# A change to a kernel

A Trainium2 kernel in raw Bass. Each change is traced through the code before it is run; then its result is given, and at the end why.

## The inputs

From the reference program:

~~~python
D_MODEL = 1024
BATCH = 1
SEQ = 2048
DEPTH = 1
EPS = 1e-6
GLA_HEADS = 4
GLA_DK = 48
GLA_DV = 96
GLA_QK_WIDTH = GLA_HEADS * GLA_DK
GLA_WIDTH = GLA_HEADS * GLA_DV
GLA_RANK = 16
GLA_GATE_NORM = 16.0
GLA_CHUNK = 64
FOX_HEADS = 6
FOX_DH = 64
FOX_WIDTH = FOX_HEADS * FOX_DH
FOX_BLOCK = 128
MEM_LEN = 256
MEM_HEADS = 4
MEM_DH = 64
MEM_WIDTH = MEM_HEADS * MEM_DH
MIX_WIDTH = GLA_WIDTH + FOX_WIDTH + MEM_WIDTH
IN_SPLITS = (GLA_QK_WIDTH, GLA_QK_WIDTH, GLA_WIDTH, GLA_RANK, GLA_WIDTH,
             FOX_WIDTH, FOX_WIDTH, FOX_WIDTH, FOX_HEADS, FOX_WIDTH,
             MEM_WIDTH, MEM_WIDTH)
IN_COLS = sum(IN_SPLITS)
kernel_name = "hymba_gla_fox_memory_block"
_drawn_inputs = setup_inputs
def setup_inputs(seed: int = 0) -> dict:
    key = jax.random.key(seed)
    ks = jax.random.split(key, 14)
    f32 = jnp.float32
    nrm = lambda k, s: jax.random.normal(k, s, f32)
    return {
        "x": nrm(ks[0], (BATCH, SEQ, D_MODEL)),
        "mem": nrm(ks[1], (BATCH, MEM_LEN, D_MODEL)),
        "norm_g": 1.0 + 0.02 * nrm(ks[2], (DEPTH, D_MODEL)),
        "w_in": nrm(ks[3], (DEPTH, D_MODEL, IN_COLS)) * D_MODEL ** -0.5,
        "w_alpha_up": nrm(ks[4], (DEPTH, GLA_RANK, GLA_QK_WIDTH)) * GLA_RANK ** -0.5,
        "b_alpha": 0.1 * nrm(ks[5], (DEPTH, GLA_QK_WIDTH)),
        "b_forget": 2.0 + 0.5 * nrm(ks[6], (DEPTH, FOX_HEADS)),
        "gla_norm_g": 1.0 + 0.02 * nrm(ks[7], (DEPTH, GLA_DV)),
        "mem_norm_g": 1.0 + 0.02 * nrm(ks[8], (DEPTH, D_MODEL)),
        "w_mem_kv": nrm(ks[9], (DEPTH, D_MODEL, 2 * MEM_WIDTH)) * D_MODEL ** -0.5,
        "w_out": nrm(ks[10], (DEPTH, MIX_WIDTH, D_MODEL)) * MIX_WIDTH ** -0.5,
        "final_norm_g": 1.0 + 0.02 * nrm(ks[11], (D_MODEL,)),
    }
def setup_inputs(seed=0):
    import zlib
    import numpy as np
    out = dict(_drawn_inputs(seed))
    spreads = {}
    factors = {'norm_g': 3.728,
     'b_alpha': 3.483,
     'gla_norm_g': 8.0,
     'mem_norm_g': 8.0,
     'final_norm_g': 2.829}
    for name, (base, spread) in spreads.items():
        noise = np.random.default_rng([zlib.crc32(name.encode()), seed]).standard_normal(out[name].shape)
        drawn = base * np.exp(spread * noise) if base else spread * noise
        out[name] = __import__('jax').numpy.asarray(drawn.astype(out[name].dtype))
    for name, factor in factors.items():
        out[name] = (out[name] * factor).astype(out[name].dtype)
    return out
~~~

## The kernel

This version passes the check below. Parts that the changes do not touch are left out, as marked.

~~~python
import concourse.bass as bass
from concourse import mybir
from contextlib import ExitStack
F32 = mybir.dt.float32
F32R = mybir.dt.float32r
BF16 = mybir.dt.bfloat16
ALU = mybir.AluOpType
ACT = mybir.ActivationFunctionType
AX = mybir.AxisListType
P = 128
D = 1024
T = 2048
M = 256
KT = D // P
TT = T // P
EPS = 1e-6
CH = 512
NCH = T // CH
GLA_H, GLA_DK, GLA_DV, GLA_R, GLA_C, GLA_GATE = 4, 48, 96, 16, 64, 16.0
FOX_H, DH = 6, 64
MEM_H = 4
# ... lines 22 to 29 left out
HI, LO = 0, 1
PASSES = [(HI, HI), (HI, LO), (LO, HI)]
class Scratch:
    def __init__(self, nc):
        def dram(name, shape, dt):
            return nc.dram_tensor(name, shape, dt).ap()
        self.split = dram("scr_split", [NSPLIT, 2, P, T], F32)
        self.gates = dram("scr_gates", [NGATE, P, T], F32)
        self.raw = dram("scr_raw", [NRAW * P, T], F32)
        self.fox_v = dram("scr_fox_v", [FOX_H, P, TT, 2 * DH], F32)
        self.mem_k = dram("scr_mem_k", [2, 2, P, M], F32)
        self.mem_v = dram("scr_mem_v", [MEM_H, P, 2, 2 * DH], F32)
        self.lr = dram("scr_lr", [GLA_R, T], F32)
        self.gla_b = dram("scr_gla_b", [64 + GLA_DK, 2, T], F32)
# ... lines 44 to 52 stand in the diff
        self.nc.clear_and_free_semaphores(self.cleared)
        self.nc.all_engine_barrier()
    def sb(self, name, shape, dt=F32, side="left"):
        return self.ctx.enter_context(self.nc.sbuf_tensor(f"{self.tag}_{name}", shape, dt, side=side))
    def ps(self, name, shape, dt=F32):
        return self.ctx.enter_context(self.nc.psum_tensor(f"{self.tag}_{name}", shape, dt))
    def sem(self, name):
        if self.cleared is None:
            return self.ctx.enter_context(self.nc.semaphore(f"{self.tag}_{name}"))
        sem = self.nc.alloc_semaphore(f"{self.tag}_{name}")
        self.cleared.append(sem)
        return sem
class Constants:
    MADE = 9
    def __init__(self, nc, ctx):
        k = Pools(nc, ctx, "all")
        self.ident = k.sb("ident", [P, P])
        self.ident_b = k.sb("ident_b", [P, P], BF16)
        self.fox_mask = k.sb("fox_mask", [P, P], BF16)
        self.gla_mask = k.sb("gla_mask", [P, 4, P])
        self.made = k.sem("made")
# ... lines 74 to 90 left out
def memory_keys_values(nc, scr, consts, tokens, mem, mem_norm_g, w_mem_kv):
    ident = consts.ident
    MT = M // P
    KV = 2 * MEM_H * DH
    QUARTERS = 4
# ... lines 96 to 115 stand in the diff
            t, c = divmod(i, 2)
            return slice(4 * c, 4 * c + 4), slice(t * P, (t + 1) * P)
        with nc.Block() as block:
            @block.sync
            def _(sp):
                for t in range(MT):
                    sp.dma_start(x[:, t, :], mem[0, t * P:(t + 1) * P, :]).then_inc(x_loaded[t], 16)
# ... lines 123 to 126 left out
                                 ).then_inc(w_loaded[n], 16)
                tokens.first_loads(sp)
                sp.wait_ge(ev_lo, 1)
# ... lines 130 to 140 stand in the diff
                    act.wait_ge(x_loaded[t], 16)
                    if t:
                        act.wait_ge(squared, t)
                    nc.scalar.activation(sq[:, :], x[:, t, :], ACT.Square,
                                         accum_out=ss[:, t:t + 1]).then_inc(squared, 1)
                def weights_high(q):
                    act.wait_ge(w_loaded[2 * q // QUARTERS], 16)
                    ks = slice(QK * q, QK * (q + 1))
                    nc.scalar.activation(wp[HI][:, ks, :], w[:, ks, :], ACT.Copy).then_inc(w_hi, 1)
                for i in range(2 * MT):
# ... lines 151 to 155 left out
                    nc.scalar.activation(xT[HI][:, ks, cols], tps[i % 2][:, :, :], ACT.Copy).then_inc(hi_done, 1)
                tokens.squares(act, 0, 0)
                act.wait_ge(k_done, MT)
# ... lines 159 to 168 stand in the diff
                nc.vector.tensor_scalar(ms[:, :], ss[:, :], 1.0 / D, EPS, ALU.mult, ALU.add).then_inc(mean_done, 1)
                dve.wait_ge(g_loaded, 16)
                dve.wait_ge(rstd_done, 1)
                for t in range(MT):
                    dve.wait_ge(x_loaded[t], 16)
                    nc.vector.scalar_tensor_tensor(xn[:, t, :], x[:, t, :], rstd[:, t:t + 1], g[:, :],
                                                   ALU.mult, ALU.mult).then_inc(normed, 1)
                def weights_low(q):
                    dve.wait_ge(w_hi, q + 1)
                    ks = slice(QK * q, QK * (q + 1))
                    nc.vector.tensor_tensor(wp[LO][:, ks, :], w[:, ks, :], wp[HI][:, ks, :].bitcast(F32),
                                            ALU.subtract).then_inc(w_lo, 1)
                for i in range(2 * MT):
# ... lines 182 to 184 left out
                    dve.wait_ge(hi_done, i + 1)
                    ks, cols = columns(i)
                    nc.vector.tensor_tensor(xT[LO][:, ks, cols], tps[i % 2][:, :, :], xT[HI][:, ks, cols].bitcast(F32),
                                            ALU.subtract).then_inc(lo_done, 1)
                tokens.normalise(dve, 0, 0)
                dve.wait_ge(ev_hi, 1)
                nc.vector.tensor_tensor(kst[LO][:, :, :], kps[:, :, :], kst[HI][:, :, :].bitcast(F32),
# ... lines 192 to 201 stand in the diff
                pool.memset(half[:, :], -0.5).then_inc(filled, 1)
                pool.memset(tokens.half[:, :], -0.5).then_inc(filled, 1)
                pool.wait_ge(filled, 2)
                pool.wait_ge(mean_done, 1)
                nc.gpsimd.tensor_tensor(rstd[:, :], ms[:, :], half[:, :], ALU.pow).then_inc(rstd_done, 1)
                for kk in range(KT):
                    tokens.split_weights(pool, kk)
                    if kk == KT // 2 - 1:
                        tokens.rstds(pool, 0, 0)
                    if kk == KT - 2:
                        tokens.rstds(pool, 0, 1)
            @block.tensor
            def _(pe):
                pe.wait_ge(consts.made, consts.MADE)
                for i in range(2 * MT):
                    t, c = divmod(i, 2)
                    pe.wait_ge(normed, t + 1)
                    if i >= 2:
                        pe.wait_ge(lo_done, i - 1)
                    for j in range(4):
                        kk = 4 * c + j
                        mm = nc.tensor.transpose(tps[c][:, j, :], xn[:, t, kk * P:(kk + 1) * P], ident[:, :])
                    mm.then_inc(transposed, 1)
                pe.wait_ge(lo_done, 2 * MT)
                for i in range(MT):
                    for kk in range(KT):
                        pe.wait_ge(w_lo, kk // QK + 1)
                        for n, (a, b) in enumerate(PASSES):
                            mm = nc.tensor.matmul(kps[:, i, :], wp[a][:, kk, i * P:(i + 1) * P], xT[b][:, kk, :],
                                                  start=(kk == 0 and n == 0), stop=(kk == KT - 1 and n == 2))
                    mm.then_inc(k_done, 1)
                tokens.transposes(pe, 0, 0, first=True)
                for t in range(MT):
                    for kk in range(KT):
                        for n, (a, b) in enumerate(PASSES):
# ... lines 237 to 243 stand in the diff
        self.nc, self.scr, self.ident, self.norm_g, self.w_tok = nc, scr, ident, norm_g, w_tok
        self.x_t = x[0].rearrange("(t p) d -> t p d", p=P)
        k, r = Pools(nc, ctx, "tok"), Pools(nc, ctx_steps, "tok")
        self.g = r.sb("g", [P, D], side="right")
        self.xin = opening.raw_weights
        self.xn = r.sb("xn", [P, D], side="right")
        self.ssq, self.mean, self.rstd, self.half = (r.sb(n, [P, 1], side="right") for n in ("ssq", "mean", "rstd", "half"))
# ... lines 251 to 265 stand in the diff
            if t == 0:
                sp.dma_start(self.g[:, :], self.norm_g[0].partition_broadcast(P)).then_inc(self.g_loaded, 16)
        for kk in range(KT):
            if kk >= self.RAW:
                sp.wait_ge(self.w_lo, kk - self.RAW + 1)
            sp.dma_start(self.w_raw[kk % self.RAW][:, :], self.w_tok[:, kk, :]
                         ).then_inc(self.w_loaded[kk % self.RAW], 16)
    def split_weights(self, pool, kk):
        raw, hi = self.w_raw[kk % self.RAW], self.w[HI][:, kk, :]
        pool.wait_ge(self.w_loaded[kk % self.RAW], 16 * (kk // self.RAW + 1))
        pool.tensor_scalar(hi, raw[:, :], 1.0, 1.0, ALU.mult, ALU.mult).then_inc(self.w_hi, 1)
        pool.wait_ge(self.w_hi, kk + 1)
        pool.tensor_tensor(self.w[LO][:, kk, :], raw[:, :], hi.bitcast(F32), ALU.subtract).then_inc(self.w_lo, 1)
# ... lines 279 to 284 left out
    def rstds(self, pool, h, s):
        t = 2 * h + s
        pool.wait_ge(self.mean_done, t + 1)
        pool.wait_ge(self.normed, t)
        pool.tensor_tensor(self.rstd[:, :], self.mean[:, :], self.half[:, :], ALU.pow).then_inc(self.rstd_done, 1)
    def normalise(self, dve, h, s):
        t = 2 * h + s
        dve.wait_ge(self.squared, t + 1)
        dve.tensor_scalar(self.mean[:, :], self.ssq[:, :], 1.0 / D, EPS, ALU.mult, ALU.add).then_inc(self.mean_done, 1)
# ... lines 294 to 296 left out
        dve.scalar_tensor_tensor(self.xn[:, :], self.xin[s][:, :], self.rstd[:, :], self.g[:, :],
                                 ALU.mult, ALU.mult).then_inc(self.normed, 1)
    def transposes(self, pe, h, s, first=False):
        t = 2 * h + s
        pe.wait_ge(self.normed, t + 1)
        for c in range(2):
            if not first:
                pe.wait_ge(self.lo_done, 2 * t - 1 + c)
# ... lines 305 to 308 left out
    def high_part(self, act, h, s):
        t = 2 * h + s
        for c in range(2):
            act.wait_ge(self.transposed, 2 * t + c + 1)
            act.activation(self.slot[s][HI][:, 4 * c:4 * c + 4, :], self.tps[c][:, :, :], ACT.Copy
                           ).then_inc(self.hi_done, 1)
    def low_part(self, dve, h, s):
        t = 2 * h + s
        for c in range(2):
            dve.wait_ge(self.hi_done, 2 * t + c + 1)
            dve.tensor_tensor(self.slot[s][LO][:, 4 * c:4 * c + 4, :], self.tps[c][:, :, :],
                              self.slot[s][HI][:, 4 * c:4 * c + 4, :].bitcast(F32), ALU.subtract
                              ).then_inc(self.lo_done, 1)
def project_tokens(nc, scr, tk, hT, fglr, w_cols):
    V = FOX_H * DH
# ... lines 324 to 335 stand in the diff
            with eng.Fori(1, TT // 2 - 1) as h:
                for s in range(2):
                    step(h, s, True, True)
            step(TT // 2 - 1, 0, True, False)
            step(TT // 2 - 1, 1, False, False)
        with nc.Block() as block:
            @block.sync
            def _(sp):
                def store(t, s):
                    sp.wait_ge(v_lo, t + 1)
                    sp.dma_start(scr.fox_v[:, :, bass.ds(t, 1), :].rearrange("h p a c -> p h (a c)"),
                                 vst[s][:, :, :, :].rearrange("p h a c -> p h (a c)").bitcast(F32)).then_inc(v_stored[s], 16)
                def step(h, s, _, more):
                    t = 2 * h + s
                    if more:
# ... lines 351 to 367 stand in the diff
                    t = 2 * h + s
                    act.wait_ge(tk.hi_done, 2 * t + 2)
# ... lines 370 to 375 stand in the diff
                    if one_more:
                        act.wait_ge(multiplied, t)
                        act.wait_ge(kept_hi, t)
                        act.wait_ge(kept_lo, t)
                        tk.high_part(nc.scalar, h + s, 1 - s)
                    if two_more:
                        tk.squares(nc.scalar, h + 1, s)
# ... lines 383 to 389 stand in the diff
            @block.vector
            def _(dve):
                def step(h, s, one_more, two_more):
                    t = 2 * h + s
                    if one_more:
                        tk.low_part(nc.vector, h + s, 1 - s)
                    if two_more:
                        tk.normalise(nc.vector, h + 1, s)
                    dve.wait_ge(v_hi, t + 1)
                    nc.vector.tensor_copy(fglr[:, bass.ds(t, 1), :].rearrange("p a c -> p (a c)"),
# ... lines 400 to 405 stand in the diff
                def keep_low(h, s):
                    t = 2 * h + s
                    pool.wait_ge(tk.lo_done, 2 * t + 2)
                    pool.sem_inc(pool_goes, 1)
                    nc.gpsimd.tensor_copy(hT[LO][:, :, bass.ds(t * P, P)], slot[s][LO][:, :, :].bitcast(F32)
                                          ).then_inc(kept_lo, 1)
                keep_low(0, 0)
                def step(h, s, one_more, two_more):
                    if two_more:
                        tk.rstds(nc.gpsimd, h + 1, s)
                    if one_more:
# ... lines 417 to 422 stand in the diff
                    t = 2 * h + s
                    if one_more:
                        tk.transposes(nc.tensor, h + s, 1 - s)
                    pe.wait_ge(tk.lo_done, 2 * t + 2)
                    if isinstance(h, int) and h == 0:
                        pe.wait_ge(tk.w_lo, KT)
                    else:
                        pe.wait_ge(v_lo, t - 1)
                    for kk in range(KT):
                        for n, (a, b) in enumerate(PASSES):
                            mm = nc.tensor.matmul(mps[s][:, 0:TOK_C], slot[s][a][:, kk, :], w[b][:, kk, :],
# ... lines 434 to 439 stand in the diff
    UNITS = NCOL * NCH
    G0 = 34
    STEPS = T // P
    M0 = 71
    TURNS = MEM_H * NCH
# ... lines 445 to 448 left out
    def sends(cls, u):
        return 2 if cls.KINDS[u // NCH] == "split" else 1
# ... lines 451 to 461 left out
def columns_and_linear_attention(nc, scr, ident, gla_mask, opening, tk, hT, fglr, w_cols, b_forget, w_alpha_up, b_alpha,
# ... lines 463 to 473 left out
    Z_UNITS = {10 + 2 * g: g for g in range(NCH)}
    LR_UNIT, CLEAR_UNIT = 7, 24
    gs = 1.0 / GLA_GATE
    QT, MB = CH // P, M // P
    MSCALE = DH ** -0.5
    turns = [(2 * r + e, g) for r in range(MEM_H // 2) for g in range(NCH) for e in range(2)]
# ... lines 480 to 486 stand in the diff
        bup = [k.sb(f"bup{p}", [KR, 1]) for p in range(PAIRS)]
        gn = k.sb("gn", [P, 3])
# ... lines 489 to 495 stand in the diff
            rT, a_full = kr.sb("rT", [FGLR, T]), kr.sb("a", [FOX_H, T])
            parts = [kr.sb(f"part{i}", [FOX_H, T], F32R) for i in (HI, LO)]
            rps = kr.ps("rps", [P, T])
        f, a = rT[0:FOX_H, :], a_full[:, :]
        decay_ctx = ExitStack()
        with decay_ctx:
            kz = Pools(nc, decay_ctx, "decay")
# ... lines 503 to 505 left out
        with gla_ctx:
            kg = Pools(nc, gla_ctx, "gla")
# ... lines 508 to 517 left out
            kps, aps, ops, ots = (kg.ps(n, [P, CH]) for n in ("kps", "aps", "ops", "ots"))
            kvps = [kg.ps(f"kvps{e}", [P, CH]) for e in range(2)]
        mka, mkb, mv = ([k.sb(f"m{n}{h}", sh, F32R) for h in range(MEM_H)] for n, sh in (
            ("ka", [P, M]), ("kb", [P, M]), ("v", [P, M // P, 2 * DH])))
        mq = [k.sb(f"mq{s}", [P, CH], F32R) for s in range(2)]
        prob = [k.sb(f"prob{s}", [P, QT, M]) for s in range(2)]
        mgate, low, o = k.sb("mgate", [P, CH]), k.sb("low", [P, CH]), k.sb("o", [P, CH])
        pT = [[k.sb(f"pT{j}{i}", [P, CH], F32R) for i in (HI, LO)] for j in range(MB)]
        om = k.sb("om", [P, CH])
# ... lines 527 to 535 stand in the diff
            k.sem, ("pads w_loaded gn_loaded lr_loaded kept z_done z_abs z_min z_exp z_ln la_done b_done "
                    "b_stored cleared").split())
        (in_loaded0, in_loaded1, v_loaded0, v_loaded1, gate_loaded0, gate_loaded1, tail_done, ep_done, em_done, ee_done, vT_done, v_copied,
         qd_done, qpad_done, k_decayed, prep_done, kT_done, attn_done, kv_done, o_done, oT_done, k_copied, masked,
         state_done, squared, ms_done, rstd_done, on_done, gate_ready, mixed, mix_stored0,
         mix_stored1) = map(
            k.sem, ("in_loaded0 in_loaded1 v_loaded0 v_loaded1 gate_loaded0 gate_loaded1 tail_done ep_done em_done ee_done vT_done v_copied "
                    "qd_done qpad_done k_decayed prep_done kT_done attn_done kv_done o_done oT_done k_copied masked "
                    "state_done squared ms_done rstd_done on_done gate_ready mixed mix_stored0 "
                    "mix_stored1").split())
        (kv_loaded0, kv_loaded1, mq_loaded0, mq_loaded1, m_filled, m_scored, m_reduced, m_maxed, m_expd, m_inverted,
         m_normed, m_transposed, m_pt_hi, m_pt_lo, m_weighed, m_low, m_added, m_gate_loaded, m_gated) = map(
            k.sem, ("kv_loaded0 kv_loaded1 mq_loaded0 mq_loaded1 m_filled m_scored m_reduced m_maxed m_expd m_inverted "
# ... lines 549 to 553 left out
        cols_loaded, stored, m_stored = tk.cols_loaded, opening.stored, opening.memory_stored
# ... lines 555 to 559 left out
        with nc.Block() as block:
            @block.sync
            def _(sp):
                def load_inputs(n):
# ... lines 564 to 567 left out
                    else:
                        sp.wait_ge(cleared, CLEARS)
                        sp.wait_ge(b_stored, 16 * NCH)
                        for parity in range(2):
                            sp.wait_ge(stored[parity], CU.sent_before(4 * 6 + parity))
# ... lines 573 to 583 left out
                def load_gate(n):
                    if n >= 2:
                        sp.wait_ge(mixed, n - 1)
                    if n % NCH == 0:
                        last = NCH * (NRAW + 2) + n // NCH
                        sp.wait_ge(stored[last % 2], CU.sent_before(last + 2))
# ... lines 590 to 640 left out
                def open_first_head(n):
                    def send(dst, src):
                        sp.dma_start(dst.bitcast(F32), src).then_inc(opening.loaded, 16)
                    def split(tile, part):
                        return scr.split[tile, part, half(0), 0:CH]
# ... lines 646 to 729 left out
            def _(pe):
# ... lines 731 to 839 left out
                mm.then_inc(rows_t, 1)
                for u in range(CU.UNITS):
# ... lines 842 to 865 left out
                        memory_scores(t)
                    if c == 0:
# ... lines 868 to 876 stand in the diff
            @block.scalar
            def _(act):
# ... lines 879 to 898 left out
                def copy_values(n):
# ... lines 900 to 902 left out
                    nc.scalar.activation(vt[:, :], ots[:, 0:GV], ACT.Copy).then_inc(v_copied, 1)
                def copy_keys(n):
# ... lines 905 to 907 left out
                    nc.scalar.activation(kt[:, :], kps[:, 0:PAIRS * KR], ACT.Copy).then_inc(k_copied, 1)
# ... lines 909 to 917 left out
                def evacuate(u):
                    j, c = divmod(u, NCH)
                    s = u % 2
# ... lines 921 to 933 stand in the diff
                    if t >= 2:
                        act.wait_ge(m_added, t - 1)
                    nc.scalar.activation(low[half(e), :], mops[t % 2][half(1 - e), :], ACT.Copy).then_inc(m_low, 1)
                def memory_high(t):
                    for j in range(MB):
# ... lines 939 to 941 left out
                        nc.scalar.activation(pT[j][HI][:, :], mtps[j][:, :], ACT.Copy).then_inc(m_pt_hi, 1)
# ... lines 943 to 955 left out
                act.wait_ge(rows_t, 1)
                nc.scalar.activation(rT[:, :], rps[0:FGLR, :], ACT.Copy).then_inc(rows_copied, 1)
                act.wait_ge(dve_rows, 1)
                nc.scalar.activation(a, f, ACT.Abs).then_inc(act_rows, 1)
                act.wait_ge(act_rows, 1)
                nc.scalar.activation(a, a, ACT.Exp, scale=-1.0).then_inc(act_rows, 1)
                act.wait_ge(act_rows, 2)
                nc.scalar.activation(a, a, ACT.Ln, bias=1.0).then_inc(act_rows, 1)
# ... lines 964 to 987 left out
            def _(dve):
# ... lines 989 to 1017 left out
                def decayed_queries(n):
# ... lines 1019 to 1021 left out
                    nc.vector.scalar_tensor_tensor(qd[n % 2][:, :, :], q[n % 2][:, :, :], GLA_DK ** -0.5, ep[:, :, :],
                                                   ALU.mult, ALU.mult).then_inc(qd_done, 1)
# ... lines 1024 to 1026 left out
                    else:
                        dve.wait_ge(cleared, CLEARS)
# ... lines 1029 to 1031 left out
                def mask(n):
# ... lines 1033 to 1035 left out
                    nc.vector.tensor_tensor(am[:, :], aps[:, :], gla_mask[:, :, :].rearrange("p h t -> p (h t)"),
                                            ALU.mult).then_inc(masked, 1)
                def normalise(n):
                    dve.wait_ge(squared, GLA_H * (n + 1))
                    nc.vector.tensor_scalar(ms[:, :], ss[:, :], 1.0 / GLA_DV, EPS, ALU.mult, ALU.add).then_inc(ms_done, 1)
# ... lines 1041 to 1045 left out
                def advance_states(n):
# ... lines 1047 to 1050 left out
                    for e in range(2):
                        m = 2 * n + e
                        for p in range(PAIRS):
                            if m:
                                dve.wait_ge(state_done, 2 * PAIRS * (m - 1) + 2 * p + 2)
                            for h in range(2):
                                rows = slice(HB * h, HB * h + GLA_DK)
                                cols = slice(h * GLA_DV, (h + 1) * GLA_DV)
                                nc.vector.scalar_tensor_tensor(
# ... lines 1060 to 1062 left out
                                    ALU.mult, ALU.add).then_inc(state_done, 1)
                def gated(n):
# ... lines 1065 to 1068 left out
                    nc.vector.tensor_tensor(mx[n % 2][:, :, :], ots[:, 0:3 * P].rearrange("p (j t) -> p j t", t=P),
                                            gate[n % 2][:, :, :], ALU.mult).then_inc(mixed, 1)
                def evacuate(u):
                    j, c = divmod(u, NCH)
                    s = u % 2
                    if CU.KINDS[j] == "split":
# ... lines 1075 to 1087 stand in the diff
                    if t >= 2:
                        dve.wait_ge(m_gated, t // 2)
                    nc.vector.tensor_tensor(o[half(e), :], mops[t % 2][half(e), :], low[half(e), :], ALU.add
                                            ).then_inc(m_added, 1)
                def memory_low_part(t, j):
                    dve.wait_ge(m_pt_hi, MB * t + j + 1)
                    nc.vector.tensor_tensor(pT[j][LO][:, :], mtps[j][:, :], pT[j][HI][:, :].bitcast(F32), ALU.subtract
                                            ).then_inc(m_pt_lo, 1)
                def memory_maxima(t, n):
                    dve.wait_ge(m_scored, 2 * t + n + 1)
                    tiles = slice(2 * n, 2 * n + 2)
                    nc.vector.tensor_reduce(mx2[:, tiles], sps[n][:, :].rearrange("p (i c) -> p i c", c=M), AX.X, ALU.max
# ... lines 1100 to 1108 left out
                def forget_sums():
                    dve.wait_ge(act_rows, 3)
                    nc.vector.scalar_tensor_tensor(f, f, 0.0, a, ALU.min, ALU.subtract).then_inc(dve_rows, 1)
# ... lines 1112 to 1115 left out
                dve.wait_ge(rows_copied, 1)
                dve.wait_ge(bias_loaded, 16)
# ... lines 1118 to 1152 left out
            def _(pool):
                def split(j):
                    s = j % 2
                    pool.wait_ge(cols_loaded[s], 16 * (j // 2 + 1))
                    if j >= 2:
                        pool.wait_ge(projected, NCH * (j - 1))
                    nc.gpsimd.tensor_scalar(w[s][HI][:, :, :], w_raw[s][:, :, :], 1.0, 1.0, ALU.mult, ALU.mult
                                            ).then_inc(w_hi, 1)
                    pool.wait_ge(w_hi, j + 1)
                    nc.gpsimd.tensor_tensor(w[s][LO][:, :, :], w_raw[s][:, :, :], w[s][HI][:, :, :].bitcast(F32),
                                            ALU.subtract).then_inc(w_lo, 1)
# ... lines 1164 to 1189 left out
                def clear_tiles():
# ... lines 1191 to 1195 left out
                    for r in range(RING):
                        for p in range(PAIRS):
                            pool.memset(S[r][p][:, :], 0.0).then_inc(cleared, 1)
# ... lines 1199 to 1203 left out
                def gates(n):
# ... lines 1205 to 1207 left out
                    for j in range(3):
                        nc.gpsimd.tensor_scalar(gate[n % 2][:, j, :], gate[n % 2][:, j, :], gn[:, j:j + 1], 1.0,
                                                ALU.mult, ALU.mult).then_inc(gate_ready, 1)
                def decayed_keys(n):
# ... lines 1212 to 1215 left out
                    nc.gpsimd.tensor_tensor(kd[:, :, :], kk_[n % 2][:, :, :], em[:, :, :], ALU.mult).then_inc(k_decayed, 1)
                    pool.wait_ge(ee_done, n + 1)
                    nc.gpsimd.tensor_tensor(kte[:, :, :], kk_[n % 2][:, :, :], ee[:, :, :], ALU.mult).then_inc(k_decayed, 1)
# ... lines 1219 to 1225 left out
                def fill_opening():
                    pool.wait_ge(w_lo, NCOL)
# ... lines 1228 to 1232 left out
                    pool.memset(kb[DH:DH + 4, :].bitcast(F32), 1.0).then_inc(opening.filled, 1)
                    pool.wait_ge(opening.filled, 2)
                def clear_keys():
# ... lines 1236 to 1238 left out
                    for h in range(MEM_H):
                        pool.memset(mkb[h][half(1), :].bitcast(F32), 0.0).then_inc(m_filled, 1)
                    pool.wait_ge(m_filled, MEM_H)
                def memory_norm(t):
                    pool.wait_ge(m_inverted, t + 1)
                    for i in range(QT):
                        nc.gpsimd.tensor_scalar(prob[t % 2][:, i, :], prob[t % 2][:, i, :], rinv[t % 2][:, i:i + 1], 1.0,
                                                ALU.mult, ALU.mult).then_inc(m_normed, 1)
                def memory_output(n):
                    pool.wait_ge(m_gate_loaded, 16 * (n + 1))
                    pool.wait_ge(m_added, 2 * (n + 1))
# ... lines 1250 to 1256 stand in the diff
                    pool.memset(wup[p][:, :], 0.0).then_inc(pads, 1)
                    pool.memset(bup[p][:, :], 0.0).then_inc(pads, 1)
                pool.memset(minus_half[:, :], -0.5)
                forget_rows()
                reset_marks()
                for u in range(CU.UNITS):
                    j, c = divmod(u, NCH)
                    if c == 0 and j >= 1 and j + 1 < NCOL:
                        split(j + 1)
# ... lines 1266 to 1287 left out
class Ring:
    def __init__(self, it, per):
        self.it, self.per = it, per
    def at(self, n):
        return self.it * self.per + n
class Opening:
    TILES = ("qa", "qb", "ka", "kb", "v")
    LOADS = 9
    def __init__(self, nc, ctx):
        k = Pools(nc, ctx, "open")
        base = nc.sbuf_base
        self.tile = k.sb("tile", [P, len(self.TILES), CH], F32R)
        self.zeroed, self.filled, self.loaded = k.sem("zeroed"), k.sem("filled"), k.sem("loaded")
        self.raw_weights = [nc.alloc_sbuf_tensor_at(f"open_raw{s}", [P, D], F32, offset=base + 4 * D * s) for s in range(2)]
        self.stored, self.memory_stored = [k.sem(f"stored{s}") for s in range(2)], k.sem("memory_stored")
    def part(self, name):
        return self.tile[:, self.TILES.index(name), :]
    def values(self):
        return self.part("v").rearrange("p (b c) -> p b c", c=2 * DH)
class Head:
    def __init__(self, nc, ctx, scr, e, opening=None):
        self.scr, self.e, self.opening = scr, e, opening
        k = Pools(nc, ctx, f"fox{e}")
        self.n0 = 0 if opening is None else 1
        self.base = nc.sbuf_base
        self.tiles = {n: k.sb(n, [P, T - CH * self.n0], F32R) for n in ("qa", "qb", "ka", "kb")}
        self.v = k.sb("v", [P, TT - 4 * self.n0, 2 * DH], F32R)
        self.zeroed, self.filled = k.sem("zeroed"), k.sem("filled")
        self.loaded = [k.sem("loaded")] if opening is None else (
            [opening.loaded] + [k.sem(f"loaded{g}") for g in range(1, NCH)])
# ... lines 1318 to 1321 left out
    def values(self, c0, n=1):
# ... lines 1323 to 1328 left out
        zeroed, filled, before = self.zeroed, self.filled, c0 - self.n0
# ... lines 1330 to 1364 left out
def forgetting_attention(nc, scr, ident, ident_b, mask, opening, first, weights_out):
# ... lines 1366 to 1380 left out
    ctx = ExitStack()
    with ctx:
# ... lines 1383 to 1398 left out
        tps = [k.ps(f"tps{b}", [P, CH]) for b in range(3)]
# ... lines 1400 to 1406 left out
        gate_loaded, stored = (gate_loaded0, gate_loaded1), weights_out.heads_stored
# ... lines 1408 to 1429 left out
        with nc.Block() as block:
# ... lines 1431 to 1657 left out
            def _(pool):
# ... lines 1659 to 1665 left out
                def round_(r, last):
                    G = Ring(r, n_turns)
                    def diagonals(t):
                        parts, sums = rparts[t % 2], rinv[t % 2]
# ... lines 1670 to 1705 left out
class OutWeights:
    OWN = 3
    ORDER = [4 * g + a for g in reversed(range(NCH)) for a in range(TT // NCH)]
    def __init__(self, nc, ctx, scr, w_out, final_norm_g):
        self.nc, self.scr, self.w_out, self.final_norm_g = nc, scr, w_out, final_norm_g
        k = Pools(nc, ctx, "outw")
        self.g = k.sb("g", [P, D])
        self.raw = [k.sb(f"raw{s}", [P, D]) for s in range(self.OWN)]
        self.mix_raw = [k.sb(f"mix{s}", [P, MIX_T, P]) for s in range(2)]
        self.loaded, self.g_loaded = [k.sem(f"loaded{kk}") for kk in range(MIX_T)], k.sem("g_loaded")
        self.mix_loaded = [k.sem(f"mix_loaded{s}") for s in range(2)]
        self.heads_stored = [k.sem(f"heads_stored{s}") for s in range(2)]
# ... lines 1718 to 1725 left out
        for kk in range(self.OWN):
# ... lines 1727 to 1729 left out
def project_out(nc, out, x, weights, head_stores):
# ... lines 1731 to 1733 left out
    ORDER, w_raw, mix_raw, g = weights.ORDER, weights.raw, weights.mix_raw, weights.g
    LAST = TT - 1
    ctx = ExitStack()
    with ctx:
# ... lines 1738 to 1740 left out
        xin, y, o = ([k.sb(f"{n}{s}", [P, D]) for s in range(2)] for n in ("x", "y", "o"))
# ... lines 1742 to 1749 left out
        x_loaded, stored = (x_loaded0, x_loaded1), (stored0, stored1)
        def parts(n):
# ... lines 1752 to 1855 left out
def hymba_block(nc, out, x, mem, norm_g, w_cols, w_tok, w_alpha_up, b_alpha, b_forget, gla_norm_g, mem_norm_g,
                w_mem_kv, w_out, final_norm_g):
    scr = Scratch(nc)
    ctx = ExitStack()
    with ctx:
# ... lines 1861 to 1864 left out
        with h_ctx:
            steps_ctx = ExitStack()
            with steps_ctx:
                tokens = TokenStage(nc, h_ctx, steps_ctx, scr, ident, x, norm_g, w_tok, opening)
                memory_keys_values(nc, scr, consts, tokens, mem, mem_norm_g, w_mem_kv)
                kh = Pools(nc, h_ctx, "h")
                hT = [kh.sb(f"T{i}", [P, KT, T], F32R) for i in (HI, LO)]
# ... lines 1872 to 1908 left out
~~~

## The check

Each version is built for the chip and then run in the instruction-level simulator with its race detector on. The run must end, and the outputs must be finite and agree with the reference within bounds. A version can fail by a data race, a semaphore race, a deadlock, NaN or inf, wrong values, a read of memory that it has not written, or a refusal by the build. The simulator fills memory that was never written with NaN and refuses most reads of bytes that still belong to an earlier tile. The race detector takes semaphore waits and drains, with what follows from them, as order. Queue order serves between TensorE's matmuls and transposes, except in the row-tile case below; on another engine it does not order a compute instruction's write after an earlier compute instruction's read, whatever the distance. It also counts as data races, when nothing orders them, two engines on one PSUM bank and 32-partition quadrant, reads included; two matmuls from different row tiles of one tiling mode into one bank and quadrant; and two Pool instructions in which different Q7 cores both read or both write the same 16 partitions, the cores being counted from each operand's start partition. A wait on an engine's compute instruction covers its earlier compute instructions. Most reads of SBUF or PSUM bytes last written under another tensor's name are refused, padding included.

## Change 1, to the kernel above

~~~diff
--- before.py
+++ after.py
@@ -44,9 +44,9 @@
         self.crow = dram("scr_crow", [4, FOX_H, T], F32)
         self.mix = dram("scr_mix", [TT, P, MIX_T, P], F32)
 class Pools:
-    def __init__(self, nc, ctx, tag, clears=False):
+    def __init__(self, nc, ctx, tag, clears=False, cleared=None):
         self.nc, self.ctx, self.tag = nc, ctx, tag
-        self.cleared = [] if clears else None
+        self.cleared = [] if clears else cleared
         if clears:
             ctx.callback(self.clear)
     def clear(self):
@@ -96,20 +96,19 @@
     QK = KT // QUARTERS
     ctx = ExitStack()
     with ctx:
-        k = Pools(nc, ctx, "mem", clears=True)
+        k = Pools(nc, ctx, "mem", cleared=tokens.cleared)
         x, g, xn, sq = k.sb("x", [P, MT, D]), k.sb("g", [P, D]), k.sb("xn", [P, MT, D]), k.sb("sq", [P, D])
         xT = [k.sb(f"xT{i}", [P, KT, M], F32R) for i in (HI, LO)]
         w = k.sb("w", [P, KT, KV])
         wp = [k.sb(f"w{i}", [P, KT, KV], F32R) for i in (HI, LO)]
         kst = [k.sb(f"k{i}", [P, MT, M], F32R) for i in (HI, LO)]
-        vst = k.sb("v", [P, MT, MEM_H, 2, DH], F32R)
         ss, ms, rstd, half = (k.sb(n, [P, MT]) for n in ("ss", "ms", "rstd", "half"))
         tps = [k.ps(f"tps{i}", [P, 4, P]) for i in range(2)]
-        kps, vps = k.ps("kps", [P, MT, M]), k.ps("vps", [P, MT, M])
+        kps, vps = k.ps("kps", [P, MT, M]), tokens.vps
         x_loaded0, x_loaded1, g_loaded, w_loaded0, w_loaded1, filled, squared, mean_done, rstd_done, normed = map(
             k.sem, "x_loaded0 x_loaded1 g_loaded w_loaded0 w_loaded1 filled squared mean_done rstd_done normed".split())
-        transposed, hi_done, lo_done, w_hi, w_lo, k_done, v_done, ev_hi, ev_lo, stored = map(
-            k.sem, "transposed hi_done lo_done w_hi w_lo k_done v_done ev_hi ev_lo stored".split())
+        transposed, hi_done, lo_done, w_hi, w_lo, k_done, ev_hi, ev_lo, stored = map(
+            k.sem, "transposed hi_done lo_done w_hi w_lo k_done ev_hi ev_lo stored".split())
         x_loaded, w_loaded = (x_loaded0, x_loaded1), (w_loaded0, w_loaded1)
         half_k = KT // 2
         def columns(i):
@@ -130,11 +129,7 @@
                 for i in range(MT):
                     for part in (HI, LO):
                         sp.dma_start(scr.mem_k[i, part], kst[part][:, i, :].bitcast(F32)).then_inc(stored, 16)
-                for t in range(MT):
-                    sp.wait_ge(ev_lo, t + 2)
-                    sp.dma_start(scr.mem_v[:, :, t, :].rearrange("h p c -> p h c"),
-                                 vst[:, t, :, :, :].rearrange("p h a c -> p h (a c)").bitcast(F32)).then_inc(stored, 16)
-                sp.wait_ge(stored, 16 * 3 * MT)
+                sp.wait_ge(stored, 16 * 2 * MT)
             @block.scalar
             def _(act):
                 for t in range(MT):
@@ -159,10 +154,6 @@
                 nc.scalar.activation(kst[HI][:, :, :], kps[:, :, :], ACT.Copy).then_inc(ev_hi, 1)
                 tokens.high_part(act, 0, 0)
                 tokens.squares(act, 0, 1)
-                act.wait_ge(v_done, MT)
-                for t in range(MT):
-                    nc.scalar.activation(vst[:, t, :, HI, :], vps[:, t, :].rearrange("p (h c) -> p h c", c=DH),
-                                         ACT.Copy).then_inc(ev_hi, 1)
             @block.vector
             def _(dve):
                 dve.wait_ge(squared, MT)
@@ -192,10 +183,6 @@
                                         ALU.subtract).then_inc(ev_lo, 1)
                 tokens.low_part(dve, 0, 0)
                 tokens.normalise(dve, 0, 1)
-                dve.wait_ge(ev_hi, 1 + MT)
-                for t in range(MT):
-                    nc.vector.tensor_tensor(vst[:, t, :, LO, :], vps[:, t, :].rearrange("p (h c) -> p h c", c=DH),
-                                            vst[:, t, :, HI, :].bitcast(F32), ALU.subtract).then_inc(ev_lo, 1)
             @block.gpsimd
             def _(pool):
                 consts.make(pool)
@@ -237,7 +224,7 @@
                             mm = nc.tensor.matmul(vps[:, t, :], xT[a][:, kk, t * P:(t + 1) * P],
                                                   wp[b][:, kk, M:2 * M],
                                                   start=(kk == 0 and n == 0), stop=(kk == KT - 1 and n == 2))
-                    mm.then_inc(v_done, 1)
+                    mm.then_inc(tokens.memory_values, 1)
 class TokenStage:
     RAW = 4
     def __init__(self, nc, ctx, ctx_steps, scr, ident, x, norm_g, w_tok, opening):
@@ -251,15 +238,24 @@
         self.w_raw = [r.sb(f"wraw{s}", [P, TOK_C], side="right") for s in range(self.RAW)]
         self.w = [r.sb(f"w{i}", [P, KT, TOK_C], F32R, side="right") for i in (HI, LO)]
         self.slot = [[k.sb(f"slot{s}{i}", [P, KT, P], F32R) for i in (HI, LO)] for s in range(2)]
+        self.tps = [k.ps(f"tps{c}", [P, 4, P]) for c in range(2)]
         self.cols_loaded = [k.sem(f"cols_loaded{s}") for s in range(2)]
+        self.v_stored = [k.sem(f"v_stored{s}") for s in range(2)]
+        self.w_col_hi, self.w_col_lo, self.projected = k.sem("w_col_hi"), k.sem("w_col_lo"), k.sem("projected")
         k = Pools(nc, ctx_steps, "tok", clears=True)
-        self.tps = [k.ps(f"tps{c}", [P, 4, P]) for c in range(2)]
+        self.cleared = k.cleared
+        self.vps = k.ps("vps", [P, M // P, M])
+        self.memory_values, self.memory_hi, self.memory_lo = k.sem("memory_values"), k.sem("memory_hi"), k.sem("memory_lo")
         self.junk = k.ps("junk", [P, 2 * CH])
         (self.g_loaded, self.w_hi, self.w_lo, self.squared, self.mean_done, self.rstd_done, self.normed,
          self.transposed, self.hi_done, self.lo_done) = map(
             k.sem, "g_loaded w_hi w_lo squared mean_done rstd_done normed transposed hi_done lo_done".split())
         self.x_loaded = [k.sem(f"x_loaded{s}") for s in range(2)]
         self.w_loaded = [k.sem(f"w_loaded{s}") for s in range(self.RAW)]
+    def raw_column(self, s):
+        return self.xin[s][:, :].rearrange("p (k c) -> p k c", c=P)
+    def column_bank(self, s):
+        return self.tps[s][:, :, :].rearrange("p a c -> p (a c)")
     def first_loads(self, sp):
         for t in range(2):
             sp.dma_start(self.xin[t][:, :], self.x_t[t]).then_inc(self.x_loaded[t], 16)
@@ -324,12 +320,14 @@
     slot, w = tk.slot, tk.w
     ctx = ExitStack()
     with ctx:
-        k = Pools(nc, ctx, "tok2", clears=True)
+        k = Pools(nc, ctx, "tok2", cleared=tk.cleared)
         vst = [k.sb(f"vst{s}", [P, FOX_H, 2, DH], F32R) for s in range(2)]
         mps = [k.ps(f"mps{s}", [P, CH]) for s in range(2)]
-        (kept_hi, kept_lo, multiplied, v_hi, v_lo, v_stored0, v_stored1, pool_goes, act_goes) = map(
-            k.sem, "kept_hi kept_lo multiplied v_hi v_lo v_stored0 v_stored1 pool_goes act_goes".split())
-        v_stored = (v_stored0, v_stored1)
+        (kept_hi, kept_lo, multiplied, v_hi, v_lo, pool_goes, act_goes) = map(
+            k.sem, "kept_hi kept_lo multiplied v_hi v_lo pool_goes act_goes".split())
+        v_stored, MT = tk.v_stored, M // P
+        def memory_values(t):
+            return tk.vps[:, t, :].rearrange("p (h c) -> p h c", c=DH), vst[t][:, 0:MEM_H, :, :]
         def steps(eng, step):
             for t in (0, 1):
                 step(0, t, True, True)
@@ -351,17 +349,19 @@
                         sp.wait_ge(tk.normed, t + 1)
                         sp.dma_start(tk.xin[s][:, :], tk.x_t[bass.ds(t + 2, 1)].rearrange("a p d -> (a p) d")
                                      ).then_inc(tk.x_loaded[s], 16)
+                    if isinstance(h, int) and h == 0:
+                        sp.wait_ge(tk.memory_lo, s + 1)
+                        sp.dma_start(scr.mem_v[:, :, s, :].rearrange("h p c -> p h c"),
+                                     vst[s][:, 0:MEM_H, :, :].rearrange("p h a c -> p h (a c)").bitcast(F32)
+                                     ).then_inc(v_stored[s], 16)
+                    if isinstance(h, int) and h == TT // 2 - 1:
+                        sp.wait_ge(tk.normed, t + 1)
+                        sp.dma_start(tk.xin[s][:, :], w_cols[s].rearrange("p k c -> p (k c)")
+                                     ).then_inc(tk.cols_loaded[s], 16)
                     if not (isinstance(h, int) and t == 0):
                         store(t - 1, 1 - s)
                 steps(sp, step)
-                for s in range(2):
-                    if s:
-                        sp.wait_ge(tk.normed, TT)
-                    sp.dma_start(tk.xin[s][:, :], w_cols[s].rearrange("p k c -> p (k c)")
-                                 ).then_inc(tk.cols_loaded[s], 16)
                 store(TT - 1, 1)
-                for s in range(2):
-                    sp.wait_ge(v_stored[s], 16 * TT // 2)
             @block.scalar
             def _(act):
                 def keep_high(h, s):
@@ -370,6 +370,10 @@
                     act.sem_inc(act_goes, 1)
                     nc.scalar.activation(hT[HI][:, :, bass.ds(t * P, P)], slot[s][HI][:, :, :].bitcast(F32), ACT.Copy
                                          ).then_inc(kept_hi, 1)
+                for t in range(MT):
+                    values, parts = memory_values(t)
+                    act.wait_ge(tk.memory_values, t + 1)
+                    nc.scalar.activation(parts[:, :, HI, :], values, ACT.Copy).then_inc(tk.memory_hi, 1)
                 keep_high(0, 0)
                 def step(h, s, one_more, two_more):
                     t = 2 * h + s
@@ -383,7 +387,7 @@
                     if one_more:
                         keep_high(h + s, 1 - s)
                     act.wait_ge(multiplied, t + 1)
-                    act.wait_ge(v_stored[s], 16 * h)
+                    act.wait_ge(v_stored[s], 16 * (h + 1))
                     nc.scalar.activation(vst[s][:, :, HI, :], mps[s][:, 0:V].rearrange("p (h c) -> p h c", c=DH),
                                          ACT.Copy).then_inc(v_hi, 1)
                 steps(act, step)
@@ -400,6 +404,11 @@
                                           mps[s][:, V:TOK_C])
                     nc.vector.tensor_tensor(vst[s][:, :, LO, :], mps[s][:, 0:V].rearrange("p (h c) -> p h c", c=DH),
                                             vst[s][:, :, HI, :].bitcast(F32), ALU.subtract).then_inc(v_lo, 1)
+                for t in range(MT):
+                    values, parts = memory_values(t)
+                    dve.wait_ge(tk.memory_hi, t + 1)
+                    nc.vector.tensor_tensor(parts[:, :, LO, :], values, parts[:, :, HI, :].bitcast(F32), ALU.subtract
+                                            ).then_inc(tk.memory_lo, 1)
                 steps(dve, step)
             @block.gpsimd
             def _(pool):
@@ -417,6 +426,14 @@
                         keep_low(h + s, 1 - s)
                 steps(pool, step)
                 pool.wait_ge(kept_lo, TT)
+                pool.wait_ge(kept_hi, TT - 1)
+                pool.wait_ge(multiplied, TT - 1)
+                pool.wait_ge(tk.cols_loaded[0], 16)
+                nc.gpsimd.tensor_scalar(slot[0][HI][:, :, :], tk.raw_column(0), 1.0, 1.0, ALU.mult, ALU.mult
+                                        ).then_inc(tk.w_col_hi, 1)
+                pool.wait_ge(tk.w_col_hi, 1)
+                nc.gpsimd.tensor_tensor(slot[0][LO][:, :, :], tk.raw_column(0), slot[0][HI][:, :, :].bitcast(F32),
+                                        ALU.subtract).then_inc(tk.w_col_lo, 1)
             @block.tensor
             def _(pe):
                 def step(h, s, one_more, _):
@@ -434,6 +451,14 @@
                                                   start=(kk == 0 and n == 0), stop=(kk == KT - 1 and n == 2))
                     mm.then_inc(multiplied, 1)
                 steps(pe, step)
+                pe.wait_ge(kept_hi, NCH)
+                pe.wait_ge(kept_lo, NCH)
+                pe.wait_ge(tk.w_col_lo, 1)
+                for kk in range(KT):
+                    for n, (a, b) in enumerate(PASSES):
+                        mm = nc.tensor.matmul(tk.column_bank(0), slot[0][a][:, kk, :], hT[b][:, kk, 0:CH],
+                                              start=(kk == 0 and n == 0), stop=(kk == KT - 1 and n == 2))
+                mm.then_inc(tk.projected, 1)
 class ColumnUnits:
     KINDS = ["raw"] * NRAW + ["gate"] * NGATE + ["split"] * NSPLIT
     FIRST_SPLIT = NRAW + NGATE
@@ -480,7 +505,7 @@
     ctx = ExitStack()
     with ctx:
         k = Pools(nc, ctx, "cg")
-        w_raw = [tile[:, :].rearrange("p (k c) -> p k c", c=P) for tile in tk.xin]
+        w_raw = [tk.raw_column(s) for s in range(2)]
         w = tk.slot
         stage = [[k.sb(f"stage{s}{i}", [P, CH]) for i in (HI, LO)] for s in range(2)]
         wup = [k.sb(f"wup{p}", [GLA_R, KR]) for p in range(PAIRS)]
@@ -489,7 +514,7 @@
         bf = k.sb("bf", [FOX_H, 1])
         dec = [k.sb(f"dec{s}", [KR, PAIRS, P // GLA_C]) for s in range(2)]
         ss, ms, rstd, minus_half = (k.sb(n, [P, GLA_H]) for n in ("ss", "ms", "rstd", "minus_half"))
-        cps = [k.ps(f"cps{s}", [P, CH]) for s in range(2)]
+        cps = [tk.column_bank(s) for s in range(2)]
         rows_ctx = ExitStack()
         with rows_ctx:
             kr = Pools(nc, rows_ctx, "rows")
@@ -527,9 +552,10 @@
         mx2 = k.sb("mx2", [P, QT])
         nm, rsum, rinv = ([k.sb(f"{n}{s}", [P, QT]) for s in range(2)] for n in ("nm", "rsum", "rinv"))
         sps, mtps, mops = ([k.ps(f"{n}{s}", [P, CH]) for s in range(2)] for n in ("sps", "mtps", "mops"))
-        (w_hi, w_lo, projected, hi_done, evacuated, bias_loaded, rows_t, rows_copied, act_rows,
+        w_hi, w_lo, projected, v_stored = tk.w_col_hi, tk.w_col_lo, tk.projected, tk.v_stored
+        (hi_done, evacuated, bias_loaded, rows_t, rows_copied, act_rows,
          dve_rows, pool_rows, rows_stored) = map(
-            k.sem, ("w_hi w_lo projected hi_done evacuated bias_loaded rows_t rows_copied act_rows "
+            k.sem, ("hi_done evacuated bias_loaded rows_t rows_copied act_rows "
                     "dve_rows pool_rows rows_stored").split())
         (pads, w_loaded, gn_loaded, lr_loaded, kept, z_done, z_abs, z_min, z_exp, z_ln, la_done, b_done,
          b_stored, cleared) = map(
@@ -868,9 +894,11 @@
                         pe.wait_ge(w_lo, j + 1)
                     if u >= 2:
                         pe.wait_ge(evacuated, u - 1)
+                    if u == 0:
+                        continue
                     for kk in range(KT):
                         for r, (a_, b_) in enumerate(PASSES):
-                            mm = nc.tensor.matmul(cps[u % 2][:, :], w[j % 2][a_][:, kk, :],
+                            mm = nc.tensor.matmul(cps[u % 2], w[j % 2][a_][:, kk, :],
                                                   hT[b_][:, kk, c * CH:(c + 1) * CH],
                                                   start=(kk == 0 and r == 0), stop=(kk == KT - 1 and r == 2))
                     mm.then_inc(projected, 1)
@@ -921,13 +949,13 @@
                     if CU.KINDS[j] == "split":
                         act.wait_ge(projected, u + 1)
                         act.wait_ge(stored[s], CU.sent_before(u))
-                        nc.scalar.activation(stage[s][HI][:, :].bitcast(F32R), cps[s][:, :], ACT.Copy).then_inc(hi_done, 1)
+                        nc.scalar.activation(stage[s][HI][:, :].bitcast(F32R), cps[s], ACT.Copy).then_inc(hi_done, 1)
                     elif CU.KINDS[j] == "gate":
                         act.wait_ge(projected, u + 1)
                         act.wait_ge(stored[s], CU.sent_before(u))
                         if c == 0:
                             act.wait_ge(evacuated, u)
-                        nc.scalar.activation(stage[s][HI][:, :], cps[s][:, :], ACT.Silu).then_inc(evacuated, 1)
+                        nc.scalar.activation(stage[s][HI][:, :], cps[s], ACT.Silu).then_inc(evacuated, 1)
                 def memory_low(t):
                     e = turns[t][0] % 2
                     act.wait_ge(m_weighed, t + 1)
@@ -1075,13 +1103,16 @@
                         dve.wait_ge(hi_done, u - NCH * CU.FIRST_SPLIT + 1)
                         if c == 0:
                             dve.wait_ge(evacuated, u)
-                        nc.vector.tensor_tensor(stage[s][LO][:, :].bitcast(F32R), cps[s][:, :], stage[s][HI][:, :],
+                        nc.vector.tensor_tensor(stage[s][LO][:, :].bitcast(F32R), cps[s], stage[s][HI][:, :],
                                                 ALU.subtract).then_inc(evacuated, 1)
                     elif CU.KINDS[j] == "raw":
                         dve.wait_ge(projected, u + 1)
                         if u >= 2:
                             dve.wait_ge(stored[s], CU.sent_before(u))
-                        nc.vector.tensor_copy(stage[s][HI][:, :], cps[s][:, :]).then_inc(evacuated, 1)
+                        else:
+                            for i in range(2):
+                                dve.wait_ge(v_stored[i], 16 * (TT // 2 + 1))
+                        nc.vector.tensor_copy(stage[s][HI][:, :], cps[s]).then_inc(evacuated, 1)
                 def memory_add(t):
                     e = turns[t][0] % 2
                     dve.wait_ge(m_low, t + 1)
@@ -1250,7 +1281,6 @@
                     if n:
                         pool.wait_ge(m_stored, 16 * n)
                     nc.gpsimd.tensor_tensor(om[:, :], o[:, :], mgate[:, :], ALU.mult).then_inc(m_gated, 1)
-                split(0)
                 pool.dma_start(bf[:, :], b_forget.rearrange("a h -> h a")).then_inc(bias_loaded, 16)
                 split(1)
                 for p in range(PAIRS):
~~~

### Trace

1. The hunks, in order.
 - `Pools` gains a `cleared` list passed in by the caller.
 - `memory_keys_values` shares `tokens.cleared`, drops its `vst`, `v_done`, value evacuation and mem_v stores, and takes `vps` from `tokens`. Its last SP wait becomes `16 * 2 * MT`, and the value matmuls increment `tokens.memory_values`.
 - `TokenStage` moves `tps` to the longer context, adds `v_stored`, `w_col_hi`, `w_col_lo`, `projected`, `vps` and three memory semaphores, and adds two view helpers.
 - `project_tokens` evacuates `vps` through `vst[t][:, 0:MEM_H]` on ACT and DVE, stores mem_v from SP, and loads `w_cols[0]` and `w_cols[1]` in the last two steps. Pool splits column 0 into `slot[0]`, and PE runs unit 0 into `tps[0]`.
 - The column stage uses `tps` as `cps`, skips unit 0 on PE, drops `split(0)`, and adds `v_stored` waits on DVE.

2. PSUM space. While the memory stage runs, the token side holds `tps` 2 banks, `vps` 1 (2 x 256 x 4 = 2048 bytes) and `junk` 2. The memory stage holds `tps` 2 and `kps` 1, which makes 8. The token stage holds 5 + `mps` 2 = 7. The column stage holds `tps` 2 and `sps`, `mtps`, `mops` 6, which makes 8 before the local groups. The group previously held `cps` 2 in the same place, so the replacement adds none. `rps` and the gla pool sit beside that list in scopes opened earlier, and the printed scopes replace two banks by two.

3. Semaphore counts of the memory stage. `stored` now gets MT x 2 = 4 DMAs of 16, so 64 = `16 * 2 * MT`. Removing `act.wait_ge(v_done, MT)` and `dve.wait_ge(ev_hi, 1 + MT)` removes two waits. The first kept ACT's reads of the value bank behind all value matmuls. The second kept DVE's reads behind both ACT reads. Their replacements need tracing.

4. The new ACT code in `project_tokens`: `act.wait_ge(tk.memory_values, t + 1)`, then `nc.scalar.activation(parts[:, :, HI, :], values, ACT.Copy).then_inc(tk.memory_hi, 1)`, for t = 0 and 1. The new DVE code: `dve.wait_ge(tk.memory_hi, t + 1)`, then a `tensor_tensor` that takes `values` from PSUM.
 By hand:
 - ACT t=0 passes at memory_values 1, reads `vps[:, 0, :]`, and sets memory_hi to 1 on completion.
 - ACT t=1 passes at memory_values 2 and reads `vps[:, 1, :]`. It waits for nothing from DVE.
 - DVE t=0 passes at memory_hi 1 and reads `vps[:, 0, :]`.
 So is DVE t=0 ordered against ACT t=1? memory_hi 1 says only that ACT t=0 finished. ACT's next wait concerns PE alone. Nothing in either direction orders the two.

5. Do those two reads share a bank? `self.vps = k.ps("vps", [P, M // P, M])` is [128, 2, 256] fp32, exactly 2048 bytes per partition, following the two whole-bank `tps` tiles. Columns 0-255 and 256-511 lie in one 2 KiB bank, and both reads span partitions 0-127, so all four quadrants. The Trainium skill's PSUM page says that two engines on one bank and quadrant collide, reads against reads and disjoint columns included, and that the hardware does not arbitrate. The check counts this as a data race. The old code avoided it: DVE waited for ev_hi 3, after both ACT reads. This is a finding.

6. A second suspicion in the same place: ACT t=0 waits for memory_values 1 only, while PE may still be writing t=1 into that bank. Those matmuls belong to the preceding `nc.Block`, and the order rests on what the end of a Block does, which is not printed. The same unknown covers Pool's `keep_low(0, 0)` writing `hT[LO]` over freed memory-stage tiles. Left undecided; step 5 does not depend on it, because both of its engines act inside one Block.

7. `vst` reuse. SP waits `tk.memory_lo >= s + 1` and sends mem_v with +16 on `v_stored[s]`. ACT's step waits `16 * (h + 1)`: at h=0 that is 16, the memory store; at h=3 it is 64, memory plus three stores; at h=7 it is 128. The next increment on that semaphore waits for v_lo, which follows the ACT wait, so no foreign increment meets it. At the end each has 1 + 8 stores, 144 = `16 * (TT // 2 + 1)`, as DVE's new wait in unit 0 and 1 demands.

8. Weight loads. SP's step h=7, s=0 (t=14) waits normed 15 before overwriting `xin[0]`, and s=1 waits normed 16. Both are produced by DVE in steps h=6, so SP does not block itself. ACT's squares of those tiles precede, through squared, mean and rstd.

9. Pool's early split. Readers of `slot[0]` for tile 14 are PE (multiplied 15), ACT (kept_hi 15) and Pool (kept_lo 16), all waited for. DVE's low part of tile 14 precedes multiplied 15 through lo_done 30. `cols_loaded[0]` 16 covers the raw data. The second Pool instruction waits `w_col_hi` 1 before reading HI. Both operands are SBUF, legal for Pool.

10. PE's unit 0 writes `tps[0]`. Its last readers are the tile 15 parts, and PE's last step has waited `tk.lo_done, 32`, with hi_done before it. The kept waits of 4 cover hT columns 0-511, four tiles of 128. `projected` becomes 1, so unit 1 brings it to 2 as DVE expects. `continue` skips only the unit's own matmuls and increment, because `mm.then_inc(projected, 1)` ends the loop body. `split(1)` waits `w_hi` 2, which is 1 from the early split plus its own.

11. Weighing. The slot, bank and counter bookkeeping of steps 7 to 10 closes. The DVE read of value tile 0 against the ACT read of value tile 1 is unordered on every schedule, and it comes at the opening of `project_tokens`, before any output. The forecast is that the race detector reports a PSUM bank conflict on `vps` between ScalarE and VectorE.

Verdict before the run: it fails with a data race (chance of passing: 5 in 100).

### Result

The version failed with a data race.

~~~text
PsumBankConflict: PSUM bank conflict (core 0): DVE READ(tok_vps) and the earlier Activation READ(tok_vps) both use PSUM bank 2, partitions 0-31, and nothing orders them: the earlier instruction is Activation instruction #17 and engine DVE is only synchronized with Activation instructions through #16.
Prior Instruction I-454 : ACT Activation wait:S[tok_memory_values]>=2 out=[dt.float32r@tok2_vst1_set:[[768, 128], [128, 4], [1, 64]]] in=[dt.float32@tok_vps_set+256:[[512, 128], [1, 256]], 0, 1, 0] func=ActivationFunctionType.Copy  update:S[tok_memory_hi]++1
Current Instruction I-590 : DVE TensorTensor wait:S[tok_memory_hi]>=1 out=[dt.float32r@tok2_vst0_set+64:[[768, 128], [128, 4], [1, 64]]] in=[dt.float32@tok_vps_set:[[512, 128], [1, 256]], dt.float32@tok2_vst0_set:[[768, 128], [128, 4], [1, 64]]] op=AluOpType.subtract  update:S[tok_memory_lo]++1
~~~

## Trying a fix

Step 5 found this fault. I-454 is ScalarE's read of `vps` tile 1 and I-590 is VectorE's read of tile 0, in bank 2. The `memory_hi` wait for 1 covers Activation only through #16. VectorE must wait for `MT`, as the old `ev_hi` wait did.

~~~diff
--- before.py
+++ after.py
@@ -407,5 +407,5 @@
                 for t in range(MT):
                     values, parts = memory_values(t)
-                    dve.wait_ge(tk.memory_hi, t + 1)
+                    dve.wait_ge(tk.memory_hi, MT)
                     nc.vector.tensor_tensor(parts[:, :, LO, :], values, parts[:, :, HI, :].bitcast(F32), ALU.subtract
                                             ).then_inc(tk.memory_lo, 1)
~~~

Both ScalarE reads of `vps` now finish before VectorE's first, and ScalarE never reads `vps` again. No cycle arises, because ScalarE reaches its second read by waiting on `memory_values` alone. No count or space changes. The remaining risk is a later fault that this early one hid: the `vst` stores left in flight into the column stage, the early split of column 0, or left-out users of the shared semaphores. The printed counts close, so passing is likely. Chance of passing: 86 in 100.

The patched version passed the check.

The run confirms the cause: with `dve.wait_ge(tk.memory_hi, MT)` the check passes, though the patched version was not run on a chip. The patch cures the fault and adds no more order than one bank needs. It gives up only the overlap of VectorE's first subtraction with ScalarE's second copy, and keeps the rest of the change. The order could also be made the other way, with ScalarE's second copy waiting for `memory_lo` 1 and VectorE keeping its wait of `t + 1`; that version was not run.

## Why change 1 failed

The rule that decides the case is in the Trainium skill's PSUM page and in the check: two engines are kept apart by bank and quadrant, reads included. The kernel before the change was protected by `dve.wait_ge(ev_hi, 1 + MT)`.

A chip would be harmed too when the reads overlap: the page measured ScalarE-read against VectorE-read raising `PSUM_COLLISION`, mostly with wrong data. This kernel was not run on one.

The trace in hindsight. The trace's forecast was right, and by the real cause. Steps 4 and 5 decided it and hold: the first by running both t = 0 and t = 1 and finding no order between DVE's read and ACT's second, the second by placing both halves in one bank. The recounts hold: 64 for `stored`, 144 for `v_stored`, `lo_done` 30 and 32, `w_col_hi` 2. Step 2 is loose on one point: `rps` and the gla tiles do not come on top of its 8 banks, because the printed indentation closes their scopes before `sps`, `mtps` and `mops` are allocated.

Step 6 left a doubt resting on the unprinted end of a Block: ACT reading tile 0 while PE may still write tile 1. The patched version keeps ACT's `t + 1` wait and passed, so the check accepts that order. The closures of steps 7 to 10 agree with that pass.

To carry over. When an evacuation moves and its single wait for all tiles becomes a wait per tile, add up whether the tiles share one 2 KiB PSUM bank. If they do, and the accesses touch the same 32-partition quadrants, each access by one engine must be ordered before or after each access by the other, even though the columns differ and both only read. Waiting for the first engine's last read of that bank is the simplest way; taking turns tile by tile also satisfies the rule.
